# A change to a kernel

A Trainium2 kernel in raw Bass. Each change is traced through the code before it is run; then its result is given, and at the end why.

## The inputs

From the reference program:

~~~python
D_MODEL = 1024
BATCH = 1
SEQ = 256
DEPTH = 2
HEAD_DIM = 64
A_HEADS = 8
A_KV = 2
B_HEADS = 8
B_KV = 2
C_HEADS = 16
D_FF = 2816
GRID_W = 64
Q_BLOCK = 128
WINDOW = 128
NA_KH = 8
NA_KW = 16
ROPE_THETA = 10000.0
EPS = 1e-6
EVEN_IN = (A_HEADS + 2 * A_KV + B_HEADS + 2 * B_KV) * HEAD_DIM
EVEN_OUT = (A_HEADS + B_HEADS) * HEAD_DIM
ODD_IN = 3 * C_HEADS * HEAD_DIM
ODD_OUT = C_HEADS * HEAD_DIM
NEG_INF = -1e30
DEPTH_2 = 1
N_META = 16
BLK = 128
META_BLK = BLK
MLA_HEADS = 6
MLA_Q_RANK = 256
MLA_KV_RANK = 128
MLA_NOPE = 64
MLA_ROPE = 32
MLA_V = 64
DIFF_HEADS = 4
DIFF_QK = 32
DIFF_V = 2 * DIFF_QK
SWA_HEADS = 6
SWA_KV_HEADS = 2
SWA_HD = 64
REL_BUCKETS = 32
REL_MAX_DIST = 128
N_BIAS_HEADS = DIFF_HEADS + SWA_HEADS
D_FF_2 = -(-(8 * D_MODEL) // (3 * 256)) * 256
NEG_INF_2 = -1e30
D_IN = sum(IN_WIDTHS)
IN_OFFSETS = tuple(sum(IN_WIDTHS[:i + 1]) for i in range(len(IN_WIDTHS) - 1))
D_MIX = MLA_HEADS * MLA_V + DIFF_HEADS * DIFF_V + SWA_HEADS * SWA_HD
def setup_inputs(seed=0):
    out = dict(first_inputs(seed))
    for name, value in second_inputs(seed + 1).items():
        if name != "x":
            out[name + "_2"] = value
    return out
def setup_inputs(seed=0):
    import zlib
    import numpy as np
    out = dict(_drawn_inputs(seed))
    spreads = {}
    factors = {'a_q_norm': 5.744,
     'a_k_norm': 6.304,
     'b_sink': 8.0,
     'c_rel_bias': 2.761,
     'attn_norm_2': 3.943,
     'mla_q_norm_2': 8.0,
     'mla_kv_norm_2': 8.0,
     'diff_lambda_2': 64.0,
     'diff_subln_2': 39.177,
     'swa_sinks_2': 43.236,
     'ffn_norm_2': 4.041,
     'final_norm_2': 8.119}
    for name, (base, spread) in spreads.items():
        noise = np.random.default_rng([zlib.crc32(name.encode()), seed]).standard_normal(out[name].shape)
        drawn = base * np.exp(spread * noise) if base else spread * noise
        out[name] = __import__('jax').numpy.asarray(drawn.astype(out[name].dtype))
    for name, factor in factors.items():
        out[name] = (out[name] * factor).astype(out[name].dtype)
    return out
~~~

## The kernel

This version passes the check below. Parts that the changes do not touch are left out, as marked.

~~~python
import math
from contextlib import ExitStack
import numpy as np
import concourse.bass as bass
from concourse import mybir
F32 = mybir.dt.float32
F32R = mybir.dt.float32r
ACT = mybir.ActivationFunctionType
ALU = mybir.AluOpType
AX = mybir.AxisListType
P = 128
D = 1024
SEQ = 256
TT = SEQ // P
KT = D // P
FF = 2816
FT = FF // P
RING = 6
# ... lines 19 to 24 stand in the diff
KH, KW = 8, 16
META = 16
KEYS2 = SEQ + META
KEY_AT = (0, P + META)
META_AT = P
SEEN = (P + META, KEYS2)
NEG = -1e30
# ... lines 32 to 41 left out
ODD_GROUPS = [(c, 512) for c in range(2 * D, ODD_IN, 512)]
PAIRS = 8
# ... lines 44 to 57 left out
MROWS = 64
# ... lines 59 to 77 left out
    cc, sc = rope_table(pos % GRID_W, HD // 2)
# ... lines 79 to 99 left out
    cc, sc = rope_table(pos % GRID_W, HD // 2)
# ... lines 101 to 108 left out
def constants():
    parts = constant_parts()
# ... lines 111 to 120 left out
STEPS = [("ffn", 3 * FT), ("even", 12), ("out", KT), ("ffn", 3 * FT), ("ffn", 3 * FT), ("odd", 24),
         ("out", KT), ("ffn", 3 * FT), ("second", IN2_BLOCKS), ("out", KT), ("ffn", 3 * FT)]
FIRST = [sum(n for _, n in STEPS[:i]) for i in range(len(STEPS))]
BLOCKS = sum(n for _, n in STEPS)
# ... lines 125 to 149 left out
        at = [h in z for z in SWA_PAIRS].index(True)
# ... lines 151 to 157 left out
EVEN_U, ODD_U, SECOND_U = make_units()
# ... lines 159 to 164 left out
PAIR_NO, BANK_NO = {}, {}
# ... lines 166 to 198 left out
def build(nc, a, out):
    ctx = ExitStack()
    with ctx:
        def sb(name, shape, dt=F32):
            return ctx.enter_context(nc.sbuf_tensor("sb_" + name, shape, dt))
        def sem(name):
            return ctx.enter_context(nc.semaphore(name))
        w_raw = sb("w_raw", [P, RING, BLK])
        w_hi = sb("w_hi", [P, RING, BLK], F32R)
        w_lo = sb("w_lo", [P, RING, BLK], F32R)
# ... lines 209 to 221 left out
        small = sb("small", [P, 640])
# ... lines 223 to 232 left out
        gain_last = qt[:, 0:4, :].rearrange("p a c -> p (a c)")
# ... lines 234 to 240 left out
        gu = ctx.enter_context(nc.psum_tensor("gu", [P, 2, 2, 512], F32))
# ... lines 242 to 254 left out
        xn = flat[:, 3584:3584 + TT * D].rearrange("p (t c) -> p t c", t=TT)
# ... lines 256 to 266 left out
        inner_sq = flat[:, 0:2048].rearrange("p (b c) -> p b c", b=4)
# ... lines 268 to 291 left out
            return x[:, 2 * b:2 * b + 2, :].rearrange("p k c -> p (k c)")
        meta_x, meta_xn = mwork[:, 0:D], mwork[:, D:2 * D]
        sq_sum, mean_sq, rstd = small[:, 0:24], small[:, 24:48], small[:, 48:72]
        hsum, hmean, hrstd = small[:, 72:104], small[:, 104:136], small[:, 136:168]
        neg_max, p_sum, e_sink, p_rcp = (
            small[:, c:c + TT * N_PB].rearrange("p (b t) -> p b t", b=N_PB) for c in range(460, 460 + 4 * TT * N_PB, TT * N_PB))
        sinks, neg_sinks = small[:, 184:198], small[:, 200:214]
# ... lines 299 to 305 stand in the diff
        q_gain_col, q_gain_swap = small[:, 448:449], small[:, 449:450]
        cq_gain_col, ckv_gain_col = small[:, 456:458], small[:, 458:459]
        r_square, r_scale = small[:, 452:454], small[:, 454:456]
        k_gain, sub_gain = head_gain[:, 0:HD], head_gain[:, HD:2 * HD]
        loaded = [sem(f"loaded{i}") for i in range(RING)]
        gain_rows_loaded, gain_turned, gain_ready = sem("gain_rows_loaded"), sem("gain_turned"), sem("gain_ready")
        gains_loaded, ones_set = sem("gains_loaded"), sem("ones_set")
        bias_loaded = [sem(f"bias_loaded{i}") for i in range(N_BT)]
        x_loaded, consts_loaded, stored, dist_stored = sem("x_loaded"), sem("consts_loaded"), sem("stored"), sem("dist_stored")
        hi_done, lo_done, block_used = sem("hi_done"), sem("lo_done"), sem("block_used")
        squares, pool_step, rstd_ready, xn_ready = sem("squares"), sem("pool_step"), sem("rstd_ready"), sem("xn_ready")
        x_turned, h_hi, h_split, x_updated = sem("x_turned"), sem("h_hi"), sem("h_split"), sem("x_updated")
# ... lines 318 to 323 stand in the diff
        k_turned, k_copied, chunk_ready = sem("k_turned"), sem("k_copied"), sem("chunk_ready")
        latent_scaled, rot_copied, diff_scaled, diff_turned = sem("latent_scaled"), sem("rot_copied"), sem("diff_scaled"), sem("diff_turned")
        rot_half, w_qb_loaded = sem("rot_half"), sem("w_qb_loaded")
        meta_squares, meta_rstd, meta_xn_ready, meta_turned = sem("meta_squares"), sem("meta_rstd"), sem("meta_xn_ready"), sem("meta_turned")
        meta_hi, meta_split, out_squares, out_rstd = sem("meta_hi"), sem("meta_split"), sem("out_squares"), sem("out_rstd")
        half_copied, gu_summed, tanh_done, gated_ready = sem("half_copied"), sem("gu_summed"), sem("tanh_done"), sem("gated_ready")
        hidden_ready, hidden_hi, hidden_split = sem("hidden_ready"), sem("hidden_hi"), sem("hidden_split")
        y_first, dve_step, y_bank = sem("y_first"), sem("dve_step"), sem("y_bank")
        proj_ready, head_sums, head_rstd, prep_done = sem("proj_ready"), sem("head_sums"), sem("head_rstd"), sem("prep_done")
        meta_ready, job_done, job_copied = sem("meta_ready"), sem("job_done"), sem("job_copied")
        meta_exchanged, tile_out = sem("meta_exchanged"), sem("tile_out")
        scores_ready, max_ready, exp_ready = sem("scores_ready"), sem("max_ready"), sem("exp_ready")
        probs_ready, probs_turned, probs_t_ready = sem("probs_ready"), sem("probs_turned"), sem("probs_t_ready")
        pv_done, out_hi, out_split = sem("pv_done"), sem("out_hi"), sem("out_split")
        last_gain_loaded = sem("last_gain_loaded")
        q_table_loaded, even_row_made, even_row_copied = sem("q_table_loaded"), sem("even_row_made"), sem("even_row_copied")
        raw_copied, swapped, q_half, q_ready = sem("raw_copied"), sem("swapped"), sem("q_half"), sem("q_ready")
        keys_squared = sem("keys_squared")
        qk_ready, odd_row_made, odd_row_copied = sem("qk_ready"), sem("odd_row_made"), sem("odd_row_copied")
        near_gathered, near_loaded, near_masked, near_stored = sem("near_gathered"), sem("near_loaded"), sem("near_masked"), sem("near_stored")
        lam_sums, lam_exp, dist_done, dist_ready = sem("lam_sums"), sem("lam_exp"), sem("dist_done"), sem("dist_ready")
        tables_ready, diff_hi, diff_split = sem("tables_ready"), sem("diff_hi"), sem("diff_split")
        row_made, row_copied, scaled = sem("row_made"), sem("row_copied"), sem("scaled")
        expanded, ident_loaded = sem("expanded"), sem("ident_loaded")
        diff_copied, latent_made = sem("diff_copied"), sem("latent_made")
        latent_copied, latent_loaded = sem("latent_copied"), sem("latent_loaded")
# ... lines 350 to 388 left out
        def _(sp):
            def load(n, slot, src, width):
                if not isinstance(n, int) or n >= RING:
                    sp.wait_ge(lo_done, n - RING + 1)
                dst = w_raw[:, slot, 0:width[0] * width[1]].rearrange("p (k c) -> p k c", k=width[0])
                sp.dma_start(dst, src).then_inc(loaded[slot], 16)
# ... lines 395 to 422 left out
            for t in range(TT):
                sp.dma_start(x_rows[:, t, :], a["x"][0, t * P:(t + 1) * P, :]).then_inc(x_loaded, 16)
            for step in PLAN:
                if step[0] == "ffn":
                    ffn_loads(FIRST[step[1]], *FFN_W[step[2]])
                if step[0] == "mix":
# ... lines 429 to 439 left out
                    if step[2] == "second":
# ... lines 441 to 452 left out
                        for h0, h1 in SWA_PAIRS:
                            if h1 - h0 == 1:
                                load(n, n % RING, w_in_v[:, :, IN2_SQ + HD * h0:IN2_SQ + HD * h0 + P], (KT, P))
                            else:
                                sp.wait_ge(lo_done, n - RING + 1)
                                dst = w_raw[:, n % RING, :].rearrange("p (k c) -> p k c", k=KT)
                                for i, h in enumerate((h0, h1)):
                                    c0 = IN2_SQ + HD * h
                                    sp.dma_start(dst[:, :, HD * i:HD * i + HD], w_in_v[:, :, c0:c0 + HD]).then_inc(loaded[n % RING], 16)
# ... lines 462 to 466 left out
                    if step[2] == "odd":
                        for pair in range(PAIRS):
                            for c0 in (pair * P, D + pair * P):
                                load(n, n % RING, w_in_v[:, :, c0:c0 + P], (KT, P))
                                n += 1
                    for k in OUT_ORDER[step[2]]:
                        load(n, n % RING, w_out[k * P:(k + 1) * P, :].rearrange("p (k c) -> p k c", k=1), (1, D))
                        n += 1
# ... lines 475 to 481 stand in the diff
        def _(pool):
            steps = [0]
            def chain(ins):
                steps[0] += 1
                ins.then_inc(pool_step, 1)
                pool.wait_ge(pool_step, steps[0])
            def sum_inner_squares():
                acc = sq_acc[:, 1, :]
                pool.wait_ge(inner_squares, 2)
                chain(nc.gpsimd.tensor_tensor(acc, inner_sq[:, 0, :], inner_sq[:, 1, :], ALU.add))
                pool.wait_ge(inner_squares, 3)
                chain(nc.gpsimd.tensor_tensor(acc, acc, inner_sq[:, 2, :], ALU.add))
                pool.wait_ge(inner_squares, 4)
                chain(nc.gpsimd.tensor_tensor(acc, acc, inner_sq[:, 3, :], ALU.add))
                nc.gpsimd.tensor_tensor(acc[:, 0:SEQ], acc[:, 0:SEQ], acc[:, SEQ:2 * SEQ], ALU.add).then_inc(inner_added, 1)
            def power(dst, src, rows=P):
                return nc.gpsimd.tensor_tensor(dst, src, minus_half[0:rows, :].broadcast_to([rows, src.shape[1]]), ALU.pow)
            def norm_rstd(j):
                i, c = INDEX[j], RSTD_COL[j]
                if j == 0:
                    pool.wait_ge(row_squares, TT)
                    chain(nc.gpsimd.tensor_scalar(mean_sq[:, c:c + TT], sq_sum[:, c:c + TT], 1.0 / D, EPS, ALU.mult, ALU.add))
                    power(rstd[:, c:c + TT], mean_sq[:, c:c + TT]).then_inc(rstd_ready, 1)
# ... lines 505 to 518 left out
                power(rstd[:, c:c + TT], mean_sq[:, c:c + TT]).then_inc(rstd_ready, 1)
            def rows_rstd(done, count, rows, c, sem_out):
                pool.wait_ge(done, count)
                chain(nc.gpsimd.tensor_scalar(mean_sq[0:rows, c:c + 1], sq_sum[0:rows, c:c + 1], 1.0 / D, EPS, ALU.mult, ALU.add))
                power(rstd[0:rows, c:c + 1], mean_sq[0:rows, c:c + 1], rows).then_inc(sem_out, 1)
            def head_norm(count, c0, c1, width, rows=P):
                pool.wait_ge(head_sums, count)
                chain(nc.gpsimd.tensor_scalar(hmean[0:rows, c0:c1], hsum[0:rows, c0:c1], 1.0 / width, EPS, ALU.mult, ALU.add))
                nc.gpsimd.tensor_tensor(hrstd[0:rows, c0:c1], hmean[0:rows, c0:c1],
                                        minus_half[0:rows, :].broadcast_to([rows, c1 - c0]), ALU.pow).then_inc(head_rstd, 1)
# ... lines 529 to 566 left out
            def axial_keys():
# ... lines 568 to 571 left out
                parts = lambda z: z.rearrange("p (h a c) -> p h a c", h=2, a=2)
# ... lines 573 to 607 left out
            def near_table():
# ... lines 609 to 615 left out
                for g in range(2):
# ... lines 617 to 624 left out
                    for r in range(0, 4 * n_rows, 2):
                        nc.gpsimd.tensor_tensor(rows[:, r:r + 2], rows[:, r:r + 2], mask, ALU.add).then_inc(near_masked, 1)
# ... lines 627 to 633 left out
            def load_constants():
# ... lines 635 to 652 left out
                pool.dma_start(gain_meta, a["attn_norm_2"][0][None, :].broadcast_to([META, D])).then_inc(consts_loaded, 16)
# ... lines 654 to 715 left out
                    head_norm(7, 2, 4, 128)
                    head_norm(8, 4, 5, 128, MROWS)
                    scale_latents()
                    turn_key_rows()
                    load_biases(BIASES["second"][0] + N_BT + 3, N_BIAS - N_BT - 3)
                    head_norm(9, 8, 16, HD)
            pool.dma_start(gain_last, a["final_norm_2"][None, :].broadcast_to([P, D])).then_inc(last_gain_loaded, 16)
# ... lines 723 to 730 stand in the diff
                act.wait_ge(loaded[slot], 16 * loads)
                if not first:
                    act.wait_ge(block_used, n - RING + 1)
                nc.scalar.activation(w_hi[:, slot, 0:w], w_raw[:, slot, 0:w], ACT.Copy).then_inc(hi_done, 1)
            def split_any(n):
                if n < BLOCKS:
                    split_hi(n, n % RING, loads_of(n), WIDTH_OF[n], n < RING)
            def norm(j):
                i, g = INDEX[j], GAIN_COL[j]
                if j == 0:
                    c = RSTD_COL[0]
                    def squares_of(t):
                        nc.scalar.activation(xn[:, t, :], x_rows[:, t, :], ACT.Square, accum_out=sq_sum[:, c + t:c + t + 1]).then_inc(row_squares, 1)
                    def gained(b):
                        act.wait_ge(x_turned, b + 1)
                        for e in range(2):
                            k = 2 * b + e
                            nc.scalar.activation(act_t[:, k, 0:SEQ], y[:, b, e * SEQ:(e + 1) * SEQ], ACT.Copy, scale=gain_t[:, g + k:g + k + 1]).then_inc(h_hi, 1)
# ... lines 749 to 764 left out
                for b in range(4):
                    act.wait_ge(x_updated, 4 * i + b + 1)
                    for k in (2 * b, 2 * b + 1):
                        nc.scalar.activation(act_t[:, k, 0:SEQ], x[:, k, :], ACT.Copy, scale=gain_t[:, g + k:g + k + 1]).then_inc(h_hi, 1)
                    nc.scalar.activation(x_sq[:, b, :], x_bank(b), ACT.Square).then_inc(squares, 1)
                if j == 7:
                    g6 = GAIN_COL[INNER]
                    for b in range(4):
                        for c, k in enumerate((2 * b, 2 * b + 1)):
                            ins = nc.scalar.activation(inner_sq[:, b, c * SEQ:(c + 1) * SEQ], x[:, k, :], ACT.Square, scale=gain_t[:, g6 + k:g6 + k + 1])
                        ins.then_inc(inner_squares, 1)
            def meta_square():
                act.wait_ge(consts_loaded, 16 * N_CONSTS)
                c = RSTD_COL[META_NORM]
                nc.scalar.activation(meta_xn[0:META, :], meta_x[0:META, :], ACT.Square, accum_out=sq_sum[0:META, c:c + 1]).then_inc(meta_squares, 1)
            def meta_to_hi():
                act.wait_ge(meta_turned, 1)
                src = y[:, 2, 0:KT * META].rearrange("p (k c) -> p k c", k=KT)
                for d in range(2):
                    ins = nc.scalar.activation(meta_v[:, :, d, d, :], src, ACT.Copy)
                ins.then_inc(meta_hi, 1)
            def final_norm():
                c = RSTD_COL[FINAL]
                act.wait_ge(y_first, 1)
                nc.scalar.activation(xn[:, 0, :], y[:, 0:2, :].rearrange("p h c -> p (h c)"), ACT.Square,
# ... lines 790 to 802 stand in the diff
            def tanh(tile, b):
                act.wait_ge(scaled, tile * 2 + 1)
                nc.scalar.activation(tanhs[:, b, :], sums[:, b, 0, :], ACT.Tanh, scale=0.5).then_inc(tanh_done, 1)
            def hidden_to_hi(tile, n_free, b, h=None):
                act.wait_ge(hidden_ready, tile + 1)
                if n_free is not None:
                    act.wait_ge(block_used, n_free + 1)
                nc.scalar.activation(hid_t[:, b if h is None else h, 0, :], hidden[:, b, :], ACT.Copy).then_inc(hidden_hi, 1)
            def ffn(n0, tile0):
# ... lines 812 to 815 left out
                nc.scalar.activation(rstd_row, y[:, 0, 0:SEQ], ACT.Copy).then_inc(row_copied, 1)
# ... lines 817 to 855 left out
            def exp(un):
# ... lines 857 to 859 left out
                if plain:
                    act.wait_ge(head_rstd, 2 + un.out[0])
                    scales = query_scale(un)
                    for t in range(TT):
                        ins = nc.scalar.activation(prob[:, b, t, 0:SEQ], gu[:, un.u % 2, 0, t * SEQ:(t + 1) * SEQ], ACT.Exp,
                                                   scale=scales[:, t:t + 1], bias=neg_max[:, b, t:t + 1], accum_out=p_sum[:, b, t:t + 1])
# ... lines 866 to 874 left out
            def copy_probs(un):
# ... lines 876 to 882 left out
                ins = nc.scalar.activation(prob_t[:, un.t % 2, 0:w], y[:, turn_bank(un), 0:w], ACT.Copy)
                if un.diff:
                    ins = nc.scalar.activation(prob_t[0:META, un.t % 2, 2 * SEQ:], y[0:META, 1 - turn_bank(un), 0:SEQ], ACT.Copy)
                ins.then_inc(probs_t_ready, 1)
            def finish_unit(un):
                if un.diff:
                    act.wait_ge(pv_done, un.t + 1)
                    h = un.diff[0]
                    dst = work[:, :, S_DO + HD * h:S_DO + HD * h + HD]
                    nc.scalar.activation(dst, y[:, 2 + out_bank(un), 0:P].rearrange("p (t c) -> p t c", t=TT), ACT.Copy).then_inc(diff_copied, 1)
                elif un.u in PAIR_NO:
                    act.wait_ge(pv_done, un.t + 1)
# ... lines 895 to 904 stand in the diff
                    if j >= 0:
                        copy_probs(ODD_U[2 * j])
                        copy_probs(ODD_U[2 * j + 1])
                    if -1 <= j < PAIRS - 1:
                        exp(ODD_U[2 * j + 2])
                        exp(ODD_U[2 * j + 3])
                    if j < PAIRS - 2:
                        split_any(n + 1)
                        n += 2
                finish_unit(ODD_U[-1])
                return n
            def latent_copy(step):
                act.wait_ge(latent_made, step + 1)
                bank = gu[:, latent_bank(step), 1, :]
                if step == 0:
                    for k in range(2):
                        ins = nc.scalar.activation(q_latent[:, k * SEQ:(k + 1) * SEQ], bank[:, k * SEQ:(k + 1) * SEQ], ACT.Copy,
                                                   scale=cq_gain_col[:, k:k + 1])
                elif step == 1:
                    ins = nc.scalar.activation(kv_latent, bank[:, 0:KEYS2], ACT.Copy, scale=ckv_gain_col)
                elif step == 2:
                    ins = nc.scalar.activation(kt[:, 6, :], bank[:, 0:KEYS2], ACT.Copy)
# ... lines 927 to 940 left out
            def second_mix(n0):
# ... lines 942 to 948 left out
                act.wait_ge(block_used, n0 + 4)
# ... lines 950 to 957 left out
                nc.scalar.activation(row6, y[:, 0, SEQ:2 * SEQ], ACT.Copy).then_inc(rows_copied, 1)
                split(5)
                for c in range(2):
                    act.wait_ge(k_turned, c + 1)
                    nc.scalar.activation(kt[:, c, :], y[:, 2 + c, 0:KEYS2], ACT.Copy).then_inc(k_copied, 1)
# ... lines 963 to 966 left out
                for j, pair in enumerate(SECOND_PAIRS):
# ... lines 968 to 971 left out
                    if j == 1:
                        act.wait_ge(block_used, n0 + 10)
# ... lines 974 to 976 left out
                        nc.scalar.activation(wcol(1, S_CQ, 416), gu[:, 1, 1, 0:416], ACT.Copy, scale=over_rms[1]).then_inc(tile_out, 1)
                        act.wait_ge(meta_ready, 3)
                        nc.scalar.activation(wcol(0, S_CQ, 416), gu[:, 0, 1, 0:416], ACT.Copy, scale=over_rms[0]).then_inc(proj_ready, 1)
                    if j == 2:
                        act.wait_ge(block_used, n0 + 12)
# ... lines 982 to 985 left out
                    if j == 3:
                        act.wait_ge(k_turned, 3)
                        nc.scalar.activation(kt[:, 2, :], gu[:, 1, 1, 0:KEYS2], ACT.Copy).then_inc(k_copied, 1)
# ... lines 989 to 998 left out
                    if j == 6:
                        for i in range(2):
                            act.wait_ge(diff_turned, i + 1)
                            nc.scalar.activation(out_pair("second", 3 + i)[:, 0:SEQ], y[:, diff_bank(i), 0:SEQ], ACT.Copy).then_inc(diff_hi, 1)
# ... lines 1003 to 1005 left out
                    if j == 1:
# ... lines 1007 to 1012 left out
                        nc.scalar.activation(mwork[0:MROWS, M_SQ:M_SQ + P], mwork[0:MROWS, M_CKV:M_CKV + P], ACT.Square,
                                             accum_out=hsum[0:MROWS, 4:5]).then_inc(head_sums, 1)
# ... lines 1015 to 1022 left out
            def even_mix(n0):
# ... lines 1024 to 1029 left out
                act.wait_ge(block_used, n0 + 2)
# ... lines 1031 to 1034 left out
                nc.scalar.activation(row6, y[:, 0, 0:SEQ], ACT.Copy).then_inc(even_row_copied, 1)
# ... lines 1036 to 1039 left out
                act.wait_ge(block_used, n0 + 4)
# ... lines 1041 to 1043 left out
                def raw(c):
                    act.wait_ge(block_used, n0 + 4 + c + 1)
# ... lines 1046 to 1053 left out
                def keys(i):
# ... lines 1055 to 1057 left out
                    nc.scalar.activation(kt[:, at:at + 2, 0:SEQ], key_bank(i).rearrange("p (a c) -> p a c", a=2), ACT.Copy).then_inc(job_copied, 1)
# ... lines 1059 to 1086 left out
            def mix(kind, n0):
# ... lines 1088 to 1097 left out
                for j, (c0, w) in enumerate(groups):
# ... lines 1099 to 1103 left out
                    act.wait_ge(block_used, n0 + 4 * j + 4)
# ... lines 1105 to 1108 left out
                    if kind == "odd" and j == 0:
                        act.wait_ge(odd_row_made, 1)
                        nc.scalar.activation(row6, y[:, 0, 0:SEQ], ACT.Copy).then_inc(odd_row_copied, 1)
# ... lines 1112 to 1137 left out
        def _(dve):
            steps = [0]
            def chain(ins):
                steps[0] += 1
                ins.then_inc(dve_step, 1)
                dve.wait_ge(dve_step, steps[0])
# ... lines 1144 to 1147 left out
            def split_any(n):
                if n < BLOCKS:
                    split_lo(n, n % RING, WIDTH_OF[n])
# ... lines 1151 to 1159 left out
            def to_x(version, b, scale):
# ... lines 1161 to 1163 left out
                else:
                    if b < 3:
                        dve.wait_ge(y_bank, 3 * (version - 1) + b + 1)
                    else:
                        dve.wait_ge(block_used, BLOCKS_BEFORE[version])
# ... lines 1169 to 1204 left out
            def add_squares(j):
# ... lines 1206 to 1212 left out
                nc.vector.tensor_tensor(acc[:, 0:SEQ], acc[:, 0:SEQ], acc[:, SEQ:2 * SEQ], ALU.add).then_inc(sums_added, 1)
            def mean_of(j):
# ... lines 1215 to 1220 left out
                else:
                    ins = nc.vector.tensor_scalar(mean_sq[:, c:c + TT], y[:, 0, 0:TT], 1.0 / D, EPS, ALU.mult, ALU.add)
# ... lines 1223 to 1230 left out
            def meta_norm():
                dve.wait_ge(meta_rstd, 1)
                c = RSTD_COL[META_NORM]
                nc.vector.scalar_tensor_tensor(out=meta_xn[0:META, :], in0=meta_x[0:META, :], scalar=rstd[0:META, c:c + 1],
# ... lines 1235 to 1237 left out
                src = y[:, 2, 0:KT * META].rearrange("p (k c) -> p k c", k=KT)
                for d in range(2):
                    ins = nc.vector.tensor_tensor(meta_v[:, :, d, 1 - d, :], src, meta_v[:, :, d, d, :].bitcast(F32), ALU.subtract)
                ins.then_inc(meta_split, 1)
            def final_norm():
                dve.wait_ge(last_gain_loaded, 16)
                c = RSTD_COL[FINAL]
# ... lines 1245 to 1257 stand in the diff
            def over_rms_of(tile, b, w):
                dve.wait_ge(gu_summed, tile * 2 + (w + 1))
                nc.vector.tensor_tensor(sums[:, b, w, :], sums[:, b, w, :], rstd_row, ALU.mult).then_inc(scaled, 1)
            def gate(tile, b):
                dve.wait_ge(tanh_done, tile + 1)
                nc.vector.scalar_tensor_tensor(out=gated[:, b, :], in0=tanhs[:, b, :], scalar=1.0, in1=sums[:, b, 0, :],
                                               op0=ALU.add, op1=ALU.mult).then_inc(gated_ready, 1)
# ... lines 1265 to 1331 left out
            def head_sums_of(c0, n, s0):
                sums_v = hsum[:, s0:s0 + TT * n].rearrange("p (t h) -> p t h", t=TT)
                nc.vector.tensor_reduce(sums_v, heads_of(c0, n), AX.X, ALU.add).then_inc(head_sums, 1)
# ... lines 1335 to 1340 left out
            def even_groups(n0):
# ... lines 1342 to 1351 left out
                def turn_query(c):
# ... lines 1353 to 1361 left out
                    nc.vector.tensor_tensor(qt[:, (c + 4) % 8, :], work[:, 0, E_Q1:E_Q1 + SEQ], work[:, 0, E_Q2:E_Q2 + SEQ],
                                            ALU.add).then_inc(q_ready, 1)
# ... lines 1364 to 1407 left out
            def chunk_out(c, n0):
                dve.wait_ge(block_used, n0 + CHUNK_BLOCK[c] + 1)
                nc.vector.scalar_tensor_tensor(out=qt[:, c, :], in0=gu[:, CHUNK_BANK[c], 1, 0:SEQ], scalar=(DQK if c < 2 else HD) ** -0.5,
                                               in1=row7, op0=ALU.mult, op1=ALU.mult).then_inc(chunk_ready, 1)
            def turn_rot(i):
# ... lines 1413 to 1418 left out
                nc.vector.tensor_tensor(qt[0:rows, 8 + i, :], tmp[:, 0:SEQ], tmp[:, SEQ:], ALU.add).then_inc(rot_copied, 1)
# ... lines 1420 to 1426 left out
            def second_mix(n0):
                def split(m):
                    split_any(n0 + AHEAD + m)
                def add_metas(i):
                    parts = [[(1, M_DK, 512, y[:, 1, :])], [(2, M_CKV + 96, 64, gu[:, 1, 1, 416:480]), (3, M_CKV, 96, gu[:, 0, 1, 416:512])],
                             [(4, M_SK, 256, gu[:, 0, 1, 0:256])]][i]
                    for done, c0, w, src in parts:
                        dve.wait_ge(meta_exchanged, done)
                        z = mwork[0:MROWS, c0:c0 + w]
                        nc.vector.tensor_tensor(z, src[0:MROWS, :], z, ALU.add).then_inc(meta_ready, 1)
# ... lines 1437 to 1527 left out
            def normalise(un):
# ... lines 1529 to 1536 left out
                if un.diff and un.diff[1]:
                    chain(nc.vector.tensor_scalar(p_rcp[:, b, :], p_rcp[:, b, :], lam, None, ALU.mult))
                    for t in range(TT):
                        w = width_of(un, t)
                        ins = nc.vector.scalar_tensor_tensor(out=prob[:, b, t, 0:w], in0=prob[:, b, t, 0:w], scalar=p_rcp[:, b, t:t + 1],
                                                             in1=prob[:, (b - 1) % N_PB, t, 0:w], op0=ALU.mult, op1=ALU.add)
# ... lines 1543 to 1550 left out
            def pair_lo(un):
                dve.wait_ge(out_hi, PAIR_NO[un.u] + 1)
                dst = out_of(un)
                nc.vector.tensor_tensor(dst[:, SEQ:], y[:, 2 + out_bank(un), 0:SEQ], dst[:, 0:SEQ].bitcast(F32),
                                        ALU.subtract).then_inc(out_split, 1)
            def to_heads(c, n0):
                dve.wait_ge(block_used, n0 + 9 + c)
                dst = (qt if c % 2 == 0 else kt)[:, c // 2, 0:SEQ]
                nc.vector.scalar_tensor_tensor(out=dst, in0=gu[:, c % 2, 1, 0:SEQ], scalar=HD ** -0.5 if c % 2 == 0 else 1.0,
                                               in1=row6, op0=ALU.mult, op1=ALU.mult).then_inc(qk_ready, 1)
# ... lines 1561 to 1571 stand in the diff
                        for un in ODD_U[2 * j + 2:2 * j + 4]:
                            normalise(un)
                    if j == PAIRS - 2:
                        split_any(n)
                        n += 1
                    if j < PAIRS - 2:
                        to_heads(2 * j + 5, n0)
                        split_any(n + 1)
                        n += 2
                pair_lo(ODD_U[-1])
                return n
            diff_out = work[:, :, S_DO:S_DO + DIFF_H * HD].rearrange("p t (h c) -> p t h c", c=HD)
            def diff_sums():
# ... lines 1585 to 1589 left out
                nc.vector.tensor_reduce(hsum[:, 8:16].rearrange("p (t h) -> p t h", t=TT), tmp, AX.X, ALU.add).then_inc(head_sums, 1)
# ... lines 1591 to 1605 left out
            def sinks_lambda_distances():
# ... lines 1607 to 1610 left out
                nc.vector.tensor_reduce(lam_s, lam_prod.rearrange("p (a c) -> p a c", a=2), AX.X, ALU.add).then_inc(lam_sums, 1)
# ... lines 1612 to 1642 left out
            scale = 1.0
            for step in PLAN:
# ... lines 1645 to 1663 left out
                if step[0] == "ffn":
                    ffn(FIRST[step[1]], FT * step[2])
                    scale = 0.5
                if step[0] == "mix":
                    mix(step[2], FIRST[step[1]])
                    scale = 1.0
            final_norm()
        @block.tensor
        def _(pe):
# ... lines 1673 to 1699 left out
            def first_tile(n, j):
                i = INDEX[j]
                for k in range(KT):
                    pe.wait_ge(h_split, 8 * i + k + 1)
                    for w in range(2):
# ... lines 1705 to 1707 left out
                        cols = slice(k * P, (k + 1) * P)
                        parts = [(w_hi, 2 * SEQ), (w_lo, SEQ)]
# ... lines 1710 to 1714 left out
                        if k == KT - 1:
                            ins.then_inc(block_used, 1)
            def opening_tile():
# ... lines 1718 to 1722 left out
                def low(w, ks):
# ... lines 1724 to 1726 left out
                    if k == KT - 1:
                        ins.then_inc(block_used, 1)
# ... lines 1729 to 1735 left out
            def gate_up(n, slot, tile, b, between=None, at=0):
                for w in range(2):
# ... lines 1738 to 1741 left out
                    for k in range(KT):
                        if between and (w, k) == (at, KT - 2):
                            between()
                        cols = slice(k * P, (k + 1) * P)
                        parts = [(w_hi, 2 * SEQ), (w_lo, SEQ)]
# ... lines 1747 to 1751 left out
                    ins.then_inc(block_used, 1)
            def cols_block(n, slot, rhs_hi, rhs_lo, first):
                s = slot % RING
                pe.wait_ge(lo_done, n + 1)
                for b in range(4):
                    for c in range(2):
                        cols = slice((2 * b + c) * P, (2 * b + c + 1) * P)
# ... lines 1759 to 1761 left out
                ins.then_inc(block_used, 1)
# ... lines 1763 to 1769 left out
            def half_block(n, kind, at, banks):
# ... lines 1771 to 1774 left out
                for b in banks:
                    for c in range(2):
                        cols = slice((2 * b + c) * P, (2 * b + c + 1) * P)
# ... lines 1778 to 1780 left out
                if banks[-1] == 3:
                    ins.then_inc(block_used, 1)
            def last_cols(n, parts, order, done, kind="ffn"):
                waited = []
                for f, b in order:
# ... lines 1786 to 1791 left out
                    last = f == len(parts) - 1
                    for c in range(2):
                        cols = slice((2 * b + c) * P, (2 * b + c + 1) * P)
                        for i, (part, rhs) in enumerate(((w_hi, rhs_hi), (w_hi, rhs_lo), (w_lo, rhs_hi))):
                            ins = nc.tensor.matmul(mixed(kind, b)[:, c * SEQ:(c + 1) * SEQ], part[:, s, cols], rhs,
                                                   start=False, stop=(last and i == 2), skip_group_check=True)
                    if last and b < 3:
                        ins.then_inc(y_bank, 1)
                    if b == 3:
                        ins.then_inc(block_used, 1)
            def last_rows(n, parts, done):
                for t in range(TT):
                    tok = slice(t * P, (t + 1) * P)
                    for f, (lhs_hi, lhs_lo) in enumerate(parts):
                        s = (n + f) % RING
                        if t == 0:
                            done(f)
                            pe.wait_ge(lo_done, n + f + 1)
                        last = f == len(parts) - 1
                        for i, (lhs, part) in enumerate(((lhs_hi, w_hi), (lhs_hi, w_lo), (lhs_lo, w_hi))):
                            for h in range(2 if t == 0 else 1):
                                ins = nc.tensor.matmul(y[:, 2 * t + h, :], lhs[:, tok], part[:, s, h * 512:(h + 1) * 512],
# ... lines 1814 to 1825 stand in the diff
                for t in range(TT):
                    tok = slice(t * P, (t + 1) * P)
                    for i, (lhs, part) in enumerate(((lhs_hi, w_hi), (lhs_hi, w_lo), (lhs_lo, w_hi))):
                        for h in range(2):
                            ins = nc.tensor.matmul(y[:, 2 * t + h, :], lhs[:, tok], part[:, s, h * 512:(h + 1) * 512],
                                                   start=False, stop=False, skip_group_check=True)
                ins.then_inc(block_used, 1)
            def add_x():
                for t in range(TT):
                    for h in range(2):
                        for c in range(4):
                            nc.tensor.matmul(y[:, 2 * t + h, c * P:(c + 1) * P], x[:, 4 * h + c, t * P:(t + 1) * P], ident,
                                             start=(c == 0), stop=False, is_transpose=True, skip_group_check=True)
            def ffn(n0, tile0, j):
# ... lines 1840 to 1885 left out
                parts = [(hid_t[:, h, 0, :], hid_t[:, h, 1, :]) for h in (1, 0, 2)]
                done = lambda f: pe.wait_ge(hidden_split, tile0 + FT - 3 + f + 1)
# ... lines 1888 to 1891 left out
            def project(kind, n0, j):
                _, groups, _, _, g0 = MIX[kind]
                for g, (c0, w) in enumerate(groups):
                    if g >= 2:
                        pe.wait_ge(proj_ready, g0 + g - 1)
                    for q in range(4):
# ... lines 1898 to 1910 left out
                        ins.then_inc(block_used, 1)
# ... lines 1912 to 1920 left out
            def second_rows(n0, first, blocks, w, tokens, metas, free=(), meta_free=()):
# ... lines 1922 to 1924 left out
                for q in range(blocks):
# ... lines 1926 to 1950 left out
                    ins.then_inc(block_used, 1)
                    yield q
            def second_chunk(c, n0):
# ... lines 1954 to 1964 left out
                for k in range(KT):
                    cols = slice(k * P, (k + 1) * P)
# ... lines 1967 to 1970 left out
                ins.then_inc(block_used, 1)
# ... lines 1972 to 2020 left out
            def second_values(j):
# ... lines 2022 to 2036 left out
                for c, q0, at in ((0, 0, 0), (1, P, SEQ)):
                    for un in units:
                        half = slice(HD * un.out[1], HD * un.out[1] + HD)
                        nc.tensor.matmul(y[half, 2 + out_bank(un), q0:SEQ], values_of(un, c), prob_t[:, un.t % 2, at:at + SEQ - q0],
                                         start=(c == 0), stop=False, skip_group_check=True)
                for un in units:
                    half = slice(HD * un.out[1], HD * un.out[1] + HD)
                    rows = slice(32 * un.out[1], 32 * un.out[1] + META)
                    nc.tensor.matmul(y[half, 2 + out_bank(un), 0:SEQ], values_of(un, 2, rows), prob_t[rows, :, 3 * P:4 * P],
                                     start=False, stop=True, skip_group_check=True).then_inc(pv_done, 1)
            def latent(step):
                bank = gu[:, latent_bank(step), 1, :]
# ... lines 2049 to 2087 left out
            def odd_chunk(c, n0):
                n = n0 + 8 + c
                s = n % RING
                pe.wait_ge(lo_done, n + 1)
                if c < 2:
                    pe.wait_ge(proj_ready, MIX["odd"][4] + c + 1)
                else:
                    pe.wait_ge(qk_ready, c - 1)
                for k in range(KT):
                    cols = slice(k * P, (k + 1) * P)
                    hi, lo = act_t[:, k, 0:SEQ], act_t[:, k, SEQ:]
                    for i, (part, rhs) in enumerate(((w_hi, hi), (w_hi, lo), (w_lo, hi))):
                        ins = nc.tensor.matmul(gu[:, c % 2, 1, 0:SEQ], part[:, s, cols], rhs,
                                               start=(k == 0 and i == 0), stop=(k == KT - 1 and i == 2))
                ins.then_inc(block_used, 1)
            def pair_scores(units):
# ... lines 2104 to 2109 left out
                for t in range(TT):
                    for un in units:
                        rows = slice(un.base, un.base + un.rows)
                        ins = nc.tensor.matmul(gu[:, un.u % 2, 0, t * SEQ:(t + 1) * SEQ], qt[rows, un.q, t * P:(t + 1) * P],
                                               kt[rows, un.k, 0:SEQ], start=(t == 0), stop=True, skip_group_check=True)
# ... lines 2115 to 2125 left out
            def pair_values(units):
# ... lines 2127 to 2129 left out
                for c in range(2):
                    for un in units:
                        half = un.out[1]
                        ins = nc.tensor.matmul(y[HD * half:HD * half + HD, 2 + out_bank(un), 0:SEQ], values_of(un, c),
                                               prob_t[:, un.t % 2, c * SEQ:(c + 1) * SEQ], start=(c == 0), stop=(c == 1))
                        if c == 1:
                            ins.then_inc(pv_done, 1)
# ... lines 2137 to 2146 stand in the diff
                    if j == PAIRS - 2:
                        half_block(n0 + 24, "odd", 0, (0, 1))
                        half_block(n0 + 24, "odd", 1, (0, 1))
                    if j == PAIRS - 1:
                        half_block(n0 + 24, "odd", 3, (0, 1))
                        half_block(n0 + 24, "odd", 4, (0, 1))
                    if j >= 0:
                        for un in pair(j):
                            pair_turn(un)
                    if j < PAIRS - 2:
                        odd_chunk(2 * j + 5, n0)
                    if j == PAIRS - 2:
                        half_block(n0 + 24, "odd", 2, (0, 1))
                half_block(n0 + 24, "odd", 5, (0, 1))
                pair_values(pair(PAIRS - 1))
            def even_rows(n0, g):
                for q in range(2):
# ... lines 2164 to 2166 left out
                    for kk in range(4):
# ... lines 2168 to 2176 left out
                        if kk == 3:
                            ins.then_inc(block_used, 1)
# ... lines 2179 to 2192 left out
            def even_query(c, n0, between=None):
# ... lines 2194 to 2200 left out
                for k in range(KT):
                    if between and k == KT // 2:
                        between()
                    cols = slice(k * P, (k + 1) * P)
# ... lines 2205 to 2208 left out
                ins.then_inc(block_used, 1)
# ... lines 2210 to 2231 left out
            def even_mix(n0):
# ... lines 2233 to 2249 left out
                for j in range(PAIRS):
# ... lines 2251 to 2262 left out
                    if j == 5:
                        pe.wait_ge(raw_copied, PAIRS)
                        half_block(n0 + 12, "even", 0, (0,))
                        half_block(n0 + 12, "even", 1, (0,))
                        pe.wait_ge(q_ready, PAIRS)
# ... lines 2268 to 2282 left out
            for un in ALL_UNITS:
                if un.u == DIFF_BEFORE:
                    for pair in range(2):
                        bank = BANK_NO["turned", pair] % 2
                        diff_bank_wait[pair] = last_user[bank]
# ... lines 2288 to 2290 left out
                bank = out_bank(un)
                waits = []
                if un.u not in PAIR_NO and bank in last_user:
                    waits.append(last_user[bank])
# ... lines 2295 to 2426 left out
~~~

## The check

Each version is built for the chip and then run in the instruction-level simulator with its race detector on. The run must end, and the outputs must be finite and agree with the reference within bounds. A version can fail by a data race, a semaphore race, a deadlock, NaN or inf, wrong values, a read of memory that it has not written, or a refusal by the build. The simulator fills memory that was never written with NaN and refuses most reads of bytes that still belong to an earlier tile.

## Change 1, to the kernel above

~~~diff
--- before.py
+++ after.py
@@ -19,6 +19,7 @@
 BLK = 1024
 AHEAD = 5
 EPS = 1e-6
+LOW = 384
 HD = 64
 GRID_W = 64
 ROWS = SEQ // GRID_W
@@ -299,7 +300,8 @@
         lam_e, lam = small[:, 216:218], small[:, 218:219]
         lam_s = small[:, 220:222]
         minus_half = small[:, 222:223]
-        last_means = small[:, 214:216]
+        last_means, mean_rest = small[:, 214:216], small[:, 199:200]
+        mean_end = small[:, 198:199]
         meta_prob = small[:, 512:640].rearrange("p (b h t c) -> p b h t c", b=2, h=2, t=TT)
         lam_in = small[:, 224:352]
         lam_prod = small[:, 352:416]
@@ -318,6 +320,7 @@
         inner_squares, inner_added = sem("inner_squares"), sem("inner_added")
         row_squares = sem("row_squares")
         sums_added, sums_made, mean_ready = sem("sums_added"), sem("sums_made"), sem("mean_ready")
+        last_half = sem("last_half")
         last_squares, last_gained, low_ready, high_ready, low_stored = (
             sem("last_squares"), sem("last_gained"), sem("low_ready"), sem("high_ready"), sem("low_stored"))
         rows_made, rows_copied, x_scaled = sem("rows_made"), sem("rows_copied"), sem("x_scaled")
@@ -475,7 +478,7 @@
             sp.wait_ge(xn_ready, 1)
             sp.dma_start(out[0, 0:P, :], xn[:, 0, :]).then_inc(stored, 16)
             sp.wait_ge(high_ready, 1)
-            sp.dma_start(out[0, P:2 * P, 512:1024], xn[:, 1, 512:1024]).then_inc(stored, 16)
+            sp.dma_start(out[0, P:2 * P, LOW:D], xn[:, 1, LOW:D]).then_inc(stored, 16)
             sp.wait_ge(stored, 16 * 2)
             sp.wait_ge(low_stored, 16)
         @block.gpsimd
@@ -723,8 +726,9 @@
             c = RSTD_COL[FINAL]
             rows_rstd(out_squares, 1, P, c, out_rstd)
             pool.wait_ge(last_squares, 2)
-            chain(nc.gpsimd.tensor_scalar(mean_sq[:, c + 1:c + 2], last_means[:, 0:1], last_means[:, 1:2], EPS, ALU.add, ALU.add))
-            power(rstd[:, c + 1:c + 2], mean_sq[:, c + 1:c + 2]).then_inc(out_rstd, 1)
+            chain(nc.gpsimd.tensor_scalar(mean_rest, last_means[:, 0:1], last_means[:, 1:2], EPS, ALU.add, ALU.add))
+            pool.wait_ge(last_squares, 3)
+            nc.gpsimd.tensor_scalar(rstd[:, c + 1:c + 2], mean_end, mean_rest, -0.5, ALU.add, ALU.pow).then_inc(out_rstd, 1)
         @block.scalar
         def _(act):
             def split_hi(n, slot, loads, w=BLK, first=False):
@@ -790,13 +794,15 @@
                                      accum_out=sq_sum[:, c:c + 1]).then_inc(out_squares, 1)
                 act.wait_ge(y_first, 2)
                 nc.scalar.activation(inner_sq[:, 0, :], y[:, 2, :], ACT.Square, scale=D ** -0.5, accum_out=last_means[:, 0:1]).then_inc(last_squares, 1)
+                act.wait_ge(last_half, 1)
+                nc.scalar.activation(inner_sq[:, 1, 0:SEQ], y[:, 3, 0:SEQ], ACT.Square, scale=D ** -0.5, accum_out=last_means[:, 1:2]).then_inc(last_squares, 1)
                 act.wait_ge(block_used, BLOCKS)
-                nc.scalar.activation(inner_sq[:, 1, :], y[:, 3, :], ACT.Square, scale=D ** -0.5, accum_out=last_means[:, 1:2]).then_inc(last_squares, 1)
+                nc.scalar.activation(inner_sq[:, 1, SEQ:], y[:, 3, SEQ:], ACT.Square, scale=D ** -0.5, accum_out=mean_end).then_inc(last_squares, 1)
                 act.wait_ge(out_rstd, 2)
                 act.wait_ge(last_gained, 1)
-                nc.scalar.activation(xn[:, 1, 0:512], xn[:, 1, 0:512], ACT.Copy, scale=rstd[:, c + 1:c + 2]).then_inc(low_ready, 1)
+                nc.scalar.activation(xn[:, 1, 0:LOW], xn[:, 1, 0:LOW], ACT.Copy, scale=rstd[:, c + 1:c + 2]).then_inc(low_ready, 1)
                 act.wait_ge(low_ready, 1)
-                act.dma_start(out[0, P:2 * P, 0:512], xn[:, 1, 0:512]).then_inc(low_stored, 16)
+                act.dma_start(out[0, P:2 * P, 0:LOW], xn[:, 1, 0:LOW]).then_inc(low_stored, 16)
             def copy_half(n, b, w):
                 act.wait_ge(block_used, n + 1)
                 nc.scalar.activation(halves[:, b, w, :], gu[:, b, w, SEQ:2 * SEQ], ACT.Copy).then_inc(half_copied, 1)
@@ -895,10 +901,10 @@
                     nc.scalar.activation(out_of(un)[:, 0:SEQ], y[:, 2 + out_bank(un), 0:SEQ], ACT.Copy).then_inc(out_hi, 1)
             def odd_attention(n):
                 for j in range(-2, PAIRS):
+                    if j < PAIRS - 2:
+                        split_any(n)
                     if j >= 1:
                         finish_unit(ODD_U[2 * j - 1])
-                    if j < PAIRS - 2:
-                        split_any(n)
                     if j == PAIRS - 1:
                         split_any(n)
                         n += 1
@@ -1245,13 +1251,13 @@
                 dve.wait_ge(out_rstd, 1)
                 nc.vector.scalar_tensor_tensor(out=xn[:, 0, :], in0=y[:, 0:2, :].rearrange("p h c -> p (h c)"),
                                                scalar=rstd[:, c:c + 1], in1=gain_last, op0=ALU.mult, op1=ALU.mult).then_inc(xn_ready, 1)
-                for h in range(2):
-                    cols = slice(h * 512, (h + 1) * 512)
-                    dve.wait_ge(last_squares, h + 1)
-                    nc.vector.tensor_tensor(xn[:, 1, cols], y[:, 2 + h, :], gain_last[:, cols], ALU.mult).then_inc(last_gained, 1)
+                for done, count, bank, c0, w in ((y_first, 2, 2, 0, 512), (last_half, 1, 3, 0, SEQ), (block_used, BLOCKS, 3, SEQ, SEQ)):
+                    dve.wait_ge(done, count)
+                    at = (bank - 2) * 512 + c0
+                    nc.vector.tensor_tensor(xn[:, 1, at:at + w], y[:, bank, c0:c0 + w], gain_last[:, at:at + w], ALU.mult).then_inc(last_gained, 1)
                 dve.wait_ge(out_rstd, 2)
-                dve.wait_ge(last_gained, 2)
-                nc.vector.tensor_scalar(xn[:, 1, 512:1024], xn[:, 1, 512:1024], rstd[:, c + 1:c + 2], None, ALU.mult).then_inc(high_ready, 1)
+                dve.wait_ge(last_gained, 3)
+                nc.vector.tensor_scalar(xn[:, 1, LOW:D], xn[:, 1, LOW:D], rstd[:, c + 1:c + 2], None, ALU.mult).then_inc(high_ready, 1)
             def add_half(tile, b, w):
                 dve.wait_ge(half_copied, tile * 2 + (w + 1))
                 nc.vector.tensor_tensor(sums[:, b, w, :], gu[:, b, w, 0:SEQ], halves[:, b, w, :], ALU.add).then_inc(gu_summed, 1)
@@ -1561,11 +1567,11 @@
             def odd_attention(n0, n):
                 dve.wait_ge(odd_row_copied, 1)
                 for j in range(-2, PAIRS):
-                    if j >= 1:
-                        pair_lo(ODD_U[2 * j - 1])
                     if j < PAIRS - 2:
                         to_heads(2 * j + 4, n0)
                         split_any(n)
+                    if j >= 1:
+                        pair_lo(ODD_U[2 * j - 1])
                     if -1 <= j < PAIRS - 1:
                         for un in ODD_U[2 * j + 2:2 * j + 4]:
                             scores(un)
@@ -1814,12 +1820,17 @@
                                                        start=False, stop=(last and i == 2), skip_group_check=True)
                         if last:
                             ins.then_inc(y_first, 1)
-                for f, (lhs_hi, lhs_lo) in enumerate(parts):
-                    s = (n + f) % RING
-                    for i, (lhs, part) in enumerate(((lhs_hi, w_hi), (lhs_hi, w_lo), (lhs_lo, w_hi))):
-                        ins = nc.tensor.matmul(y[:, 3, :], lhs[:, P:2 * P], part[:, s, 512:1024],
-                                               start=False, stop=(f == len(parts) - 1 and i == 2), skip_group_check=True)
-                    ins.then_inc(block_used, 1)
+                for half in range(2):
+                    for f, (lhs_hi, lhs_lo) in enumerate(parts):
+                        s = (n + f) % RING
+                        for i, (lhs, part) in enumerate(((lhs_hi, w_hi), (lhs_hi, w_lo), (lhs_lo, w_hi))):
+                            cols = slice(512 + half * SEQ, 512 + (half + 1) * SEQ)
+                            ins = nc.tensor.matmul(y[:, 3, half * SEQ:(half + 1) * SEQ], lhs[:, P:2 * P], part[:, s, cols],
+                                                   start=False, stop=(f == len(parts) - 1 and i == 2), skip_group_check=True)
+                        if half:
+                            ins.then_inc(block_used, 1)
+                    if half == 0:
+                        ins.then_inc(last_half, 1)
             def rows_block(n, slot, lhs_hi, lhs_lo):
                 s = slot % RING
                 pe.wait_ge(lo_done, n + 1)
@@ -2137,10 +2148,10 @@
             def odd_attention(n0):
                 pair = lambda j: ODD_U[2 * j:2 * j + 2]
                 for j in range(-2, PAIRS):
+                    if j < PAIRS - 2:
+                        odd_chunk(2 * j + 4, n0)
                     if j >= 1:
                         pair_values(pair(j - 1))
-                    if j < PAIRS - 2:
-                        odd_chunk(2 * j + 4, n0)
                     if -1 <= j < PAIRS - 1:
                         pe.wait_ge(qk_ready, 2 * j + 4)
                         pair_scores(pair(j + 1))
~~~

### Trace

1. The diff, hunk by hunk.
- `LOW = 384` is a new split column of output tile 1.
- `mean_rest` is `small[:, 199:200]` and `mean_end` is `small[:, 198:199]`.
- There is a new semaphore `last_half`.
- SP stores `LOW:D` instead of `512:1024`.
- Pool forms `mean_rest`, waits for `last_squares` 3, then makes tile 1's `rstd` in one add-and-pow.
- ACT squares `y` bank 3 in two halves, the first after `last_half`, and scales and stores `0:LOW`.
- ACT, DVE and PE `odd_attention` move the split, head or chunk work ahead of the previous pair's finishing work.
- DVE `final_norm` makes three gain products, gated by `y_first`, `last_half` and `block_used`, no longer by `last_squares`.
- PE `last_rows` writes bank 3 in two column halves of 256.

2. Space of the new scalars. `sinks` is `184:198` and `neg_sinks` is `200:214`, so columns 198 and 199 lie between them. `last_means` stays at `214:216`, and `lam_e` begins at 216. No printed slice covers the two columns. `mean_end` is written by ACT's third square and `mean_rest` by Pool, each before its first read. The placement is sound on the printed lines.

3. Pool arithmetic. `last_means[:, 0:1]` holds the mean share of columns 0 to 511, and `last_means[:, 1:2]` now holds that of 512 to 767. Their sum plus `EPS` goes to `mean_rest`, and `chain` waits for that result. After `pool.wait_ge(last_squares, 3)`, `mean_end` holds the share of 768 to 1023, so `(mean_end + mean_rest) ** -0.5` is the full reciprocal root. All operands are SBUF columns, legal for GpSimd. ACT alone increments `last_squares`, on engine completion in a strict FIFO, so the counts 2 and 3 are unambiguous.

4. Could LOW leave a gap or an overlap in tile 1? DVE products cover 0:512 (bank 2), then `at = 512`, then `at = 768`, each at its own width. ACT waits `last_gained` 1, which covers 0:512 and hence 0:384. DVE waits `last_gained` 3 and scales 384:1024. The two scalings are disjoint, and both wait for `out_rstd` 2. The stores are `0:LOW` after `low_ready` and `LOW:D` after `high_ready`. Nothing is scaled twice.

5. Accumulation in PE `last_rows`. The t loop is unchanged and writes banks 0, 1 and 2, so `y_first` reaches 1 and 2 as before. For half 0, each f runs three matmuls into `y[:, 3, 0:256]` with weight columns 512:768, and after the last f `last_half` becomes 1. Half 1 writes `y[:, 3, 256:512]` with columns 768:1024 and increments `block_used` once per f, the same total. Every matmul has `start=False`, so no `has_written` bit is cleared between the halves, and the sums keep the seed of `add_x`. The values are right.

6. Does the odd attention reorder close a cycle? PE at trip j = -2 runs chunk 0, and at j = 1 chunk 6 ahead of `pair_values(pair(0))`. Chunk 6 waits `qk_ready` 5, that is `to_heads(4)`, which DVE issues at the head of its j = 0 trip. At j = 5 chunk 14 waits `qk_ready` 13, from `to_heads(12)` at j = 4. No chunk needs work that DVE now places behind `pair_lo` of the same trip.

7. The other sides of that reorder. With `AHEAD = 5` and chunk 2j+4 as block 12+2j, the split at the head of trip j should be block 17+2j, if the count entering the loop keeps that lead. It waits `block_used` n0+12+2j, met by chunk 2j+3 in the previous PE trip. ACT `finish_unit` then waits `pv_done` from `pair_values`, which PE reaches after a chunk whose inputs are already made. DVE `pair_lo` follows `out_hi`. For j = 6 and 7 the moved block is skipped and the order is as before. The chunks use `gu[:, b, 1]` while the scores use `gu[:, b, 0]`, which are different banks. The bank waits in `pair_values` are left out, but the last user two pairs earlier is finished in an earlier trip. No deadlock shows.

8. Early scratch writes. ACT now writes `inner_sq[:, 1, 0:SEQ]`, flat 512:768, while PE still reads `hid_t` for half 1. The definition of `hid_t` is left out, so no overlap can be claimed. `xn` starts at flat 3584, clear of `inner_sq`.

9. What happens to bank 3 between `last_half` 1 and the last `block_used`? `gu` shows that 512 fp32 columns form one 2 KiB bank, so `y[:, 3, 0:256]` and `y[:, 3, 256:512]` share a bank and all four quadrants. PE increments `last_half` on half 0's last matmul and proceeds straight to half 1 without a wait. ACT wakes on `act.wait_ge(last_half, 1)` and reads `y[:, 3, 0:SEQ]`. DVE wakes on `(last_half, 1, 3, 0, SEQ)` and reads the same columns. With three parts, nine matmuls into `y[:, 3, 256:512]` are then still in front of PE, and no semaphore makes them wait for either reader.

10. Are disjoint columns a defence? The Trainium skill's PSUM page says they are not: two engines on one bank and one 32-partition quadrant collide whichever bytes they touch, and the hardware raises `PSUM_COLLISION` instead of stalling. Before the change the bank 3 square waited `block_used` `BLOCKS`, after the last matmul, so PE had left the bank. The new `last_half` wait removes exactly that order.

11. ACT against DVE on the same banks. Before, DVE waited `last_squares` h+1 before reading bank 2+h, so ACT had left it. Now both read bank 2 after `y_first` 2, and both read `y[:, 3, 0:SEQ]` after `last_half`. After `block_used` `BLOCKS` both read `y[:, 3, SEQ:]`. The DVE reads come behind its tile 0 product, which may shift the timing, but no semaphore orders the pairs. The same page counts a ScalarE read against a VectorE read as a collision.

12. Weighing. Values, counts, scratch columns and the attention reorder close on the printed lines. What remains is unordered access to `y` bank 3 by PE writing and ACT and DVE reading, and unordered ACT and DVE reads of banks 2 and 3. The PE case is the stronger, since half 1 follows `last_half` with nothing between. The bytes are disjoint, so a checker that compares bytes alone would let it through with correct values; that is the main doubt. A bank conflict in the final rows is the likeliest first failure.

Verdict before the run: it fails with a data race (chance of passing: 39 in 100).

### Result

The version was refused by the build.

~~~text
AssertionError: tensor_scalar on nc.gpsimd: op0=add and op1=pow must each be one of bypass, add, subtract, mult, max, min, is_equal, is_gt, is_ge, is_le, is_lt, the Pool engine's TENSOR_SCALAR op set (neuron-cc: NCC_IXCG966 "Instruction engine check failed (Pool)"; a bit-vector op pair is a Vector-engine-only form there, NCC_IBIR766). not_equal and the bit-vector ops run on nc.vector.tensor_scalar; divide, pow, mod and abs_max on neither engine's tensor_scalar
  line 2435, in kernel: build(nc, aps, out)
  line 484, in build: @block.gpsimd
  line 731, in _: nc.gpsimd.tensor_scalar(rstd[:, c + 1:c + 2], mean_end, mean_rest, -0.5, ALU.add, ALU.pow).then_inc(out_rstd, 1)
~~~

## Trying a fix

The message says that `tensor_scalar` on `nc.gpsimd` may not use `op1=pow`; `add` is in its permitted set. Its last frame quotes the line that makes tile 1's `rstd` from `mean_end`, `mean_rest` and `-0.5`, which the change added. The instruction is refused while it is being built, so no wait or value matters yet. The old code took the root through `power`, a `tensor_tensor` with `ALU.pow` against `minus_half`, and the kernel passed with that form. A repair has to supply the sum and the root as two Pool instructions, the second waiting for the first. The column `mean_sq[:, c + 1:c + 2]`, used for this before, can hold the sum. Keeping both on Pool preserves `mean_rest`, the wait for `last_squares` 3 and the single `out_rstd` increment. The other printed Pool `tensor_scalar` calls use only `add` and `mult`.

~~~diff
--- before.py
+++ after.py
@@ -729,5 +729,6 @@
             chain(nc.gpsimd.tensor_scalar(mean_rest, last_means[:, 0:1], last_means[:, 1:2], EPS, ALU.add, ALU.add))
             pool.wait_ge(last_squares, 3)
-            nc.gpsimd.tensor_scalar(rstd[:, c + 1:c + 2], mean_end, mean_rest, -0.5, ALU.add, ALU.pow).then_inc(out_rstd, 1)
+            chain(nc.gpsimd.tensor_tensor(mean_sq[:, c + 1:c + 2], mean_end, mean_rest, ALU.add))
+            power(rstd[:, c + 1:c + 2], mean_sq[:, c + 1:c + 2]).then_inc(out_rstd, 1)
         @block.scalar
         def _(act):
~~~

The sum uses a permitted `add`, `chain` waits for it by its own count, and `power` is the form that the passing kernel builds, so the refusal should go and `out_rstd` still reaches 2. The refusal hid everything at run time: the unordered PE, ACT and DVE accesses to `y` bank 3 from steps 9 to 11, and early scratch writes near a `hid_t` whose placement is not printed. These keep the odds moderate. Chance of passing: 60 in 100.

The patched version failed with a data race.

~~~text
PsumBankConflict: PSUM bank conflict (core 0): Activation READ(y) and the earlier DVE READ(y) both use PSUM bank 6, partitions 0-31, and nothing orders them: the earlier instruction is DVE instruction #1861 and engine Activation is only synchronized with DVE instructions through #1859. Two engines may not access one 2048-byte PSUM bank within the same 32-partition quadrant at the same time, reads included and whether or not their bytes overlap (here partitions 0-127 on DVE and 0-127 on Activation): the bank is one single-ported RAM per partition and the hardware does not arbitrate. On trn2 the NEFF runs to completion and NRT reports TRAINIUM_NC_ERROR_TYPE_PSUM_COLLISION (NRT_EXEC_COMPLETED_WITH_ERR, code 1004), a colliding read can return corrupted data and a colliding Activation or DVE write is mostly dropped; measured for every pairing of a PE write, an Activation read or write and a DVE read or write in one block, clean across quadrants and across banks. Order the two with a semaphore wait, or put them on different banks. (neuron-cc's scheduler fences such pairs, in a pass concour
~~~

### A second try, on top of the first

The first fault is gone: the version builds, and the run shows the fault it hid, which step 11 names. Bank 6 is `y[:, 2, :]`, since `gu` fills four banks if it lies first, as is likely. DVE #1861 is likely the first gain product, released by `y_first` 2; the ACT square of that bank waits for the same count, and the message finds ACT synchronized with DVE only through #1859. The new tuple dropped the old waits for `last_squares`. The same slip stands twice on bank 3, and half 1's matmuls may also meet both readers of half 0, as in step 9. A repair has to put each product behind its square, counts 1, 2 and 3, and hold half 1 until `last_gained` 2. Then the early reads of half 0 stay.

~~~diff
--- before.py
+++ after.py
@@ -1253,5 +1253,5 @@
                 nc.vector.scalar_tensor_tensor(out=xn[:, 0, :], in0=y[:, 0:2, :].rearrange("p h c -> p (h c)"),
                                                scalar=rstd[:, c:c + 1], in1=gain_last, op0=ALU.mult, op1=ALU.mult).then_inc(xn_ready, 1)
-                for done, count, bank, c0, w in ((y_first, 2, 2, 0, 512), (last_half, 1, 3, 0, SEQ), (block_used, BLOCKS, 3, SEQ, SEQ)):
+                for done, count, bank, c0, w in ((last_squares, 1, 2, 0, 512), (last_squares, 2, 3, 0, SEQ), (last_squares, 3, 3, SEQ, SEQ)):
                     dve.wait_ge(done, count)
                     at = (bank - 2) * 512 + c0
@@ -1833,4 +1833,5 @@
                     if half == 0:
                         ins.then_inc(last_half, 1)
+                        pe.wait_ge(last_gained, 2)
             def rows_block(n, slot, lhs_hi, lhs_lo):
                 s = slot % RING
~~~

Each DVE product now follows ACT's square of the same columns. Half 1 follows the second product and, through it, the second square, and ACT's third square follows half 1 through `block_used`. No cycle shows: the first two products need only `last_half`, `y_first`, the gain row and `out_rstd` 1. The remaining risks are an overlap of the early scratch writes with `hid_t`, and a left-out wait on DVE that needs the last blocks. Both seem unlikely. Chance of passing: 82 in 100.

The patched version passed the check.

The run confirms both repairs together in the simulator; the patched version was not run on a chip. The patch cures the refusal and orders the bank accesses. The early square and product of `y[:, 3, 0:SEQ]` stay, but PE now stands still between the halves until both are made, and ACT's squares no longer overlap DVE's products of the same columns. The fused add-and-pow is given up, and two Pool instructions stand in its place. No run tested the PE wait alone. The tries say "has to" too strongly: the sum need not be made on Pool, and for the two readers of one bank the square behind the product would also be an order. That `gu` lies first and that #1861 is the first gain product were guesses at left-out lines.

## Why change 1 failed

An operation that Pool's `tensor_tensor` takes is not thereby legal in its `tensor_scalar`; the message gives that instruction its own list, and pow is not on it. The assertion is raised while `build` traces the Pool block, so nothing is simulated. Before the change `power` protected these lines by raising `mean_sq` to -0.5 in a `tensor_tensor` with `minus_half` broadcast.

The second fault is a missing order between engines. By the Trainium skill's PSUM page and the second message, two engines may not use one bank in one quadrant at the same time, two reads included. Before the change DVE's wait for `last_squares` h+1 put its read of each bank behind ACT's, and ACT's wait for `block_used` `BLOCKS` put both reads of bank 3 behind PE. On the printed lines bank 3 needs an order among all three engines once it is read after `last_half`.

On a chip. The build refuses this version, so no program exists and nothing reaches a chip.

The trace in hindsight. Step 3 is true about the operands and the arithmetic but incomplete: it did not ask whether pow may be an op of Pool's `tensor_scalar`. The printed hint was that `power` and `head_norm` both take pow through `tensor_tensor`, while the printed Pool `tensor_scalar` instructions of the kernel before the change use only mult and add. The exact op set is printed only in the message.

Step 12 is wrong where it makes a bank conflict the likeliest first failure. It was the second, and the verdict's data race showed only once the build went through. The run bears out step 11 for bank 2, the ACT and DVE reads. It stopped there, so the PE conflict of steps 9 and 10, which step 12 called the stronger, was not reported by any run, although it follows from the same rule. The doubt in step 12, a checker that compares bytes alone, is settled: this one compares banks and quadrants and says that bytes need not overlap. The patched version orders all these accesses and passes, so the early scratch writes left open in step 8 and the attention reorder of steps 6 and 7 raised no objection there.

To carry over. When a change fuses two Pool instructions into one `tensor_scalar`, check each ALU op against that instruction's own op set on that engine. A pow used in Pool's `tensor_tensor` does not make pow legal in its `tensor_scalar`. A refusal by the build also leaves every race in the version untested. Where a change removes waits around a PSUM bank, check that any two engines that use the same quadrant of that bank are still ordered.
